# A change to a kernel

A Trainium2 kernel in Tile for eight cores. Each change is traced through the code before it is run; then its result is given, and at the end why.

## The inputs

From the reference program:

~~~python
D_MODEL = 1024
BATCH = 1
SEQ = 4096
DEPTH = 1
D_MIX = D_MODEL
HEAD_DIM = 64
N_HEADS = 8
N_KV_HEADS = 2
Q_PER_KV = N_HEADS // N_KV_HEADS
D_ATTN = N_HEADS * HEAD_DIM
D_KV = N_KV_HEADS * HEAD_DIM
WINDOW = 128
BLOCK = 128
N_GM_GROUPS = 8
GM_GROUP_DIM = 64
D_GM = N_GM_GROUPS * GM_GROUP_DIM
CHUNK = 128
D_IN = D_ATTN + 2 * D_KV + D_ATTN + 3 * D_GM
EPS = 1e-6
NEG_INF = -1e30
kernel_name = "hymba_style_bidir_attn_gmlp_hybrid"
_first_inputs = setup_float32
_narrow_inputs = setup_float32
_drawn_inputs = setup_float32
def setup_float32(seed: int = 0) -> dict:
    key = jax.random.key(0)
    ks = jax.random.split(key, 12)
    f32 = jnp.float32
    x = jax.random.normal(ks[0], (BATCH, SEQ, D_MODEL), f32)
    c = jax.random.normal(ks[1], (BATCH, D_MODEL), f32)
    w_ada = jax.random.normal(ks[2], (DEPTH, D_MODEL, 3 * D_MODEL), f32) * D_MODEL ** -0.5
    b_ada = jax.random.normal(ks[3], (DEPTH, 3 * D_MODEL), f32) * 0.02
    norm_gain = 1.0 + 0.01 * jax.random.normal(ks[4], (DEPTH, D_MODEL), f32)
    w_in = jax.random.normal(ks[5], (DEPTH, D_MODEL, D_IN), f32) * D_MODEL ** -0.5
    q_gain = 1.0 + 0.01 * jax.random.normal(ks[6], (DEPTH, HEAD_DIM), f32)
    k_gain = 1.0 + 0.01 * jax.random.normal(ks[7], (DEPTH, HEAD_DIM), f32)
    sink = jax.random.normal(ks[8], (DEPTH, N_HEADS), f32) * 0.5
    w_s = jax.random.normal(ks[9], (DEPTH, N_GM_GROUPS, CHUNK, CHUNK), f32) * (0.5 * CHUNK ** -0.5)
    b_s = 1.0 + 0.01 * jax.random.normal(ks[10], (DEPTH, N_GM_GROUPS, CHUNK), f32)
    w_out = jax.random.normal(ks[11], (DEPTH, D_MIX, D_MODEL), f32) * D_MIX ** -0.5
    return {"x": x, "c": c, "w_ada": w_ada, "b_ada": b_ada, "norm_gain": norm_gain,
            "w_in": w_in, "q_gain": q_gain, "k_gain": k_gain, "sink": sink,
            "w_s": w_s, "b_s": b_s, "w_out": w_out}
def setup_float32(seed=0):
    import zlib
    import numpy as np
    out = dict(_first_inputs(seed))
    spreads = {}
    factors = {'norm_gain': 8.0, 'q_gain': 8.0, 'k_gain': 8.0, 'sink': 8.0, 'b_s': 8.0}
    for name, (base, spread) in spreads.items():
        noise = np.random.default_rng([zlib.crc32(name.encode()), seed]).standard_normal(out[name].shape)
        drawn = base * np.exp(spread * noise) if base else spread * noise
        out[name] = __import__('jax').numpy.asarray(drawn.astype(out[name].dtype))
    for name, factor in factors.items():
        out[name] = (out[name] * factor).astype(out[name].dtype)
    return out
def setup_float32(seed=0):
    out = dict(_narrow_inputs(seed))
    wider = {'norm_gain': 3.51, 'q_gain': 6.61, 'k_gain': 7.17, 'b_s': 6.65}
    for name, times in wider.items():
        mean = out[name].mean()
        out[name] = (mean + times * (out[name] - mean)).astype(out[name].dtype)
    return out
def setup_float32(seed=0):
    import zlib
    import numpy as np
    out = dict(_drawn_inputs(seed))
    spreads = {}
    factors = {}
    for name, (base, spread) in spreads.items():
        noise = np.random.default_rng([zlib.crc32(name.encode()), seed]).standard_normal(out[name].shape)
        drawn = base * np.exp(spread * noise) if base else spread * noise
        out[name] = __import__('jax').numpy.asarray(drawn.astype(out[name].dtype))
    for name, factor in factors.items():
        out[name] = (out[name] * factor).astype(out[name].dtype)
    return out
def setup_inputs():
    return {k: jnp.asarray(v).astype(jnp.bfloat16) for k, v in setup_float32(0).items()}
~~~

## The kernel

This version passes the check below.

~~~python
import numpy as np
import ml_dtypes
from concourse import bass, mybir
from concourse import replica_groups as rg
BF = mybir.dt.bfloat16
F32 = mybir.dt.float32
AF = mybir.ActivationFunctionType
OP = mybir.AluOpType
AX = mybir.AxisListType
BNP = ml_dtypes.bfloat16
EPS = 1e-6
NEG = -1e30
CORES = ("core_a", "core_b", "hbm")
def input_shard_spec():
    return {"w_ada": (None, None, CORES), "b_ada": (None, CORES)}
def kernel(tc, ins, outs):
    nc = tc.nc
    x, c, w_ada, b_ada = ins["x"], ins["c"], ins["w_ada"], ins["b_ada"]
    norm_gain, w_in = ins["norm_gain"], ins["w_in"]
    q_gain, k_gain, sink = ins["q_gain"], ins["k_gain"], ins["sink"]
    w_s, b_s, w_out = ins["w_s"], ins["b_s"], ins["w_out"]
    out = outs[0]
    qi = np.arange(128)[:, None]
    ki = np.arange(384)[None, :]
    dist = np.abs(ki - 128 - qi).astype(np.float32)
    dist = np.where(dist <= 128, dist, np.float32(1e32)).astype(np.float32)
    dist_c = nc.inline_tensor(dist.astype(BNP))
    ident_c = nc.inline_tensor(np.eye(128).astype(BNP))
    edge = np.zeros((8, 256), np.float32)
    edge[0, :128] = -NEG
    edge[7, 128:] = -NEG
    edge_c = nc.inline_tensor(edge.astype(BNP))
    gsel = np.zeros((8, 3, 128), np.float32)
    for i in range(3):
        gsel[5 + i, i, :] = 1.0
    gsel_c = nc.inline_tensor(gsel.reshape(8, 384).astype(BNP))
    pid = nc.sync.partition_id()
    prv = (pid + 7) % 8
    nxt = (pid + 1) % 8
    with (
        tc.sbuf_pool(name="cst", bufs=1) as cst,
        tc.sbuf_pool(name="w2", bufs=2) as w2,
        tc.sbuf_pool(name="w3", bufs=3) as w3,
        tc.psum_pool(name="acc", bufs=4) as pacc,
        tc.psum_pool(name="psc", bufs=2) as psc,
        tc.psum_pool(name="ptr", bufs=2) as ptr,
    ):
        every = cst.tile([8, 384], F32, name="every")
        recv = cst.tile([128, 7, 4, 1024], BF, name="recv")
        with tc.collective(
            replica_groups=[list(range(8))], shared_outs=[every[:], recv[:]], sems=6
        ) as cc:
            negh = cst.tile([128, 8], F32, name="negh")
            nc.vector.memset(negh[:], -0.5)
            warm = w2.tile([128, 512], BF, tag="b1", name="warm")
            nc.vector.memset(warm[:], 0.0)
            wact = cst.tile([128, 8], F32, name="wact")
            nc.scalar.activation(out=wact[:], in_=negh[:], func=AF.Tanh)
            def rsqrt_(dst, src, add):
                n = dst.shape[-1]
                nc.gpsimd.tensor_scalar(out=dst, in0=src, scalar1=add, scalar2=None, op0=OP.add)
                nc.gpsimd.tensor_tensor(out=dst, in0=dst, in1=negh[:, 0:n], op=OP.pow)
            ident = cst.tile([128, 128], BF, name="ident")
            nc.scalar.dma_start(out=ident[:], in_=ident_c[:, :])
            crow = cst.tile([8, 128], BF, name="crow")
            wada = [w2.tile([128, 4, 384], BF, tag="pT", name=f"wada{i}") for i in range(2)]
            brow = cst.tile([1, 384], BF, name="brow")
            stg = cst.tile([10, 128], BF, name="stg")
            xt = [cst.tile([128, 1024], BF, name=f"x{b}") for b in range(6)]
            def xload(b):
                if b == 0:
                    src = x[0, bass.ds(prv * 512 + 384, 128), :]
                elif b == 5:
                    src = x[0, bass.ds(nxt * 512, 128), :]
                else:
                    src = x[0, bass.ds(pid * 512 + (b - 1) * 128, 128), :]
                nc.sync.dma_start(out=xt[b][:], in_=src)
            with tc.manual_schedule(engines={mybir.EngineType.SP}):
                nc.sync.dma_start(out=crow[:], in_=c[0, :].rearrange("(k p) -> k p", p=128))
                for i in range(2):
                    nc.sync.dma_start(
                        out=wada[i][:],
                        in_=w_ada[0, i * 512 : i * 512 + 512, :].rearrange("(k p) n -> p k n", p=128),
                    )
                nc.sync.dma_start(out=brow[:], in_=b_ada[:, :])
                for b in (1, 2, 3, 4):
                    xload(b)
                nc.sync.dma_start(out=stg[0:8, :], in_=norm_gain[0, :].rearrange("(k p) -> k p", p=128))
                for i, gsrc in enumerate((q_gain, k_gain)):
                    nc.sync.dma_start(
                        out=stg[8 + i : 9 + i, :].rearrange("o (r d) -> o r d", r=2),
                        in_=gsrc[:, :].unsqueeze(1).to_broadcast([1, 2, 64]),
                    )
            identf = cst.tile([8, 8], F32, name="identf")
            nc.vector.tensor_copy(out=identf[:], in_=ident[0:8, 0:8])
            wps = ptr.tile([128, 512], F32, tag="tr", name="wps")
            for i in range(7):
                nc.tensor.matmul(wps[:], warm[:, 0:128], warm[:], start=True, stop=True, skip_group_check=True)
            cps = ptr.tile([128, 8], BF, tag="tr", name="cps")
            nc.tensor.transpose(cps[:], crow[:], ident[0:8, 0:8])
            th = cst.tile([128, 8], F32, name="cth")
            nc.scalar.activation(out=th[:], in_=cps[:], func=AF.Tanh, scale=0.5)
            cond = cst.tile([128, 8], BF, name="cond")
            nc.vector.scalar_tensor_tensor(
                out=cond[:], in0=th[:], scalar=1.0, in1=cps[:], op0=OP.add, op1=OP.mult
            )
            aps = ptr.tile([128, 384], F32, tag="tr", name="aps")
            for k in range(8):
                nc.tensor.matmul(
                    aps[0:1, :], cond[:, k : k + 1], wada[k // 4][:, k % 4, :], start=(k == 0), stop=(k == 7)
                )
            mine = cst.tile([1, 384], F32, name="mine")
            nc.vector.scalar_tensor_tensor(
                out=mine[:], in0=aps[0:1, :], scalar=0.5, in1=brow[:], op0=OP.mult, op1=OP.add
            )
            inc = cc.remote_dma_broadcast_einops(
                every[:], mine[:], remote_sem=cc.sems[5], repeat="R p f -> S (R p) f"
            )
            cc.wait_inc(cc.sems[5], inc, acquire=[every[:]])
            def wload(name, c0, n):
                t = cst.tile([128, 8, n], BF, name=name)
                return t, w_in[0, :, c0 : c0 + n].rearrange("(k p) n -> p k n", p=128)
            with tc.manual_schedule(engines={mybir.EngineType.SP}):
                wkv, src = wload("wkv", 512, 256)
                nc.gpsimd.tensor_copy(out=wkv[0:1, 0, 0:1], in_=mine[0:1, 0:1])
                nc.sync.dma_start(out=wkv[:], in_=src)
                xload(0)
                xload(5)
                erow = cst.tile([128, 256], BF, name="erow")
                nc.gpsimd.memset(erow[:], 0.0)
                distf = cst.tile([128, 384], BF, name="distf")
                sinkb = cst.tile([128, 8], BF, name="sinkb")
                def wl(name, c0):
                    t, src = wload(name, c0, 512)
                    nc.sync.dma_start(out=t[:], in_=src)
                    return t
                wq = wl("wq", 0)
                nc.sync.dma_start(out=distf[:], in_=dist_c[:, :])
                nc.sync.dma_start(out=sinkb[:], in_=sink[0:1, :].to_broadcast([128, 8]))
                nc.sync.dma_start(out=erow[0:1, :], in_=edge_c[bass.ds(pid, 1), :])
                wvg = wl("wvg", 1792)
                wga = wl("wga", 768)
                wgg = wl("wgg", 2304)
                wu = wl("wu", 1280)
                ws = cst.tile([128, 8, 128], BF, name="ws")
                nc.sync.dma_start(out=ws[:], in_=w_s[0].rearrange("g t s -> t g s"))
                bsb = cst.tile([8, 128], BF, name="bsb")
                nc.sync.dma_start(out=bsb[:], in_=b_s[0])
                gself = cst.tile([8, 384], BF, name="gself")
                nc.sync.dma_start(out=gself[:], in_=gsel_c[:, :])
                wo = cst.tile([128, 8, 1024], BF, name="wo")
                nc.sync.dma_start(out=wo[:], in_=w_out[0].rearrange("(k p) n -> p k n", p=128))
            ssx = cst.tile([128, 6, 2], F32, name="ssx")
            rsx = cst.tile([128, 6], F32, name="rsx")
            hP = [cst.tile([128, 8, 256], BF, name=f"hP{i}") for i in range(3)]
            PAIRS = ((1, 2), (3, 4), (0, 5))
            raw = [[pacc.tile([128, 4, 2, 128], BF, tag="acc", name=f"raw{i}{h}") for h in range(2)] for i in range(2)]
            raw.append([psc.tile([128, 4, 2, 128], BF, tag="sc", name=f"raw2{h}") for h in range(2)])
            for pr, blks in enumerate(PAIRS):
                for i, b in enumerate(blks):
                    nc.scalar.activation(
                        out=hP[pr][:, 0:2, :].rearrange("p a b -> p (a b)"), in_=xt[b][:, 0:512],
                        func=AF.Square, accum_out=ssx[:, b, 0:1],
                    )
                    nc.vector.tensor_tensor_reduce(
                        out=hP[pr][:, 2:4, :].rearrange("p a b -> p (a b)"),
                        in0=xt[b][:, 512:1024], in1=xt[b][:, 512:1024], scale=1.0, scalar=1024 * EPS,
                        op0=OP.mult, op1=OP.add, accum_out=ssx[:, b, 1:2],
                    )
                    nc.gpsimd.tensor_tensor(
                        out=rsx[:, b : b + 1], in0=ssx[:, b, 0:1], in1=ssx[:, b, 1:2], op=OP.add
                    )
                    nc.gpsimd.tensor_tensor(
                        out=rsx[:, b : b + 1], in0=rsx[:, b : b + 1], in1=negh[:, 0:1], op=OP.pow
                    )
                    xh = w2.tile([128, 1024], BF, tag="b2", name=f"xh{b}")
                    nc.vector.tensor_scalar(
                        out=xh[:], in0=xt[b][:], scalar1=rsx[:, b : b + 1], scalar2=None, op0=OP.mult
                    )
                    for k in range(8):
                        nc.tensor.transpose(
                            raw[pr][k // 4][:, k % 4, i, :], xh[:, k * 128 : k * 128 + 128], ident[:]
                        )
            gps = ptr.tile([128, 10], BF, tag="tr", name="gps")
            nc.tensor.transpose(gps[:], stg[:], ident[0:10, 0:10])
            gcol = cst.tile([128, 10], F32, name="gcol")
            nc.vector.tensor_copy(out=gcol[:], in_=gps[:])
            kg = cst.tile([128, 1], F32, name="kg")
            nc.vector.scalar_tensor_tensor(
                out=kg[:], in0=gcol[:, 8:9], scalar=-8.0, in1=gcol[:, 9:10], op0=OP.mult, op1=OP.mult
            )
            ng32 = cst.tile([128, 8], F32, name="ng32")
            nc.vector.tensor_scalar(out=ng32[:], in0=gcol[:, 0:8], scalar1=32.0, scalar2=None, op0=OP.mult)
            cols = ptr.tile([128, 3, 8], F32, tag="tr", name="cols")
            for t in range(3):
                nc.tensor.transpose(cols[:, t, :], every[:, t * 128 : t * 128 + 128], identf[:])
            ada = cst.tile([128, 24], F32, name="ada")
            nc.vector.tensor_copy(out=ada[:].rearrange("p (r t) -> p t r", t=3), in_=cols[:])
            g32 = cst.tile([128, 8], F32, name="g32")
            nc.vector.scalar_tensor_tensor(
                out=g32[:], in0=ada[:, 8:16], scalar=1.0, in1=ng32[:], op0=OP.add, op1=OP.mult
            )
            for pr in range(3):
                for k in range(8):
                    sg_, sh_ = g32[:, k : k + 1], ada[:, k : k + 1]
                    so = raw[pr][k // 4][:, k % 4, :, :].rearrange("p b t -> p (b t)")
                    if k in (1, 4, 6):
                        nc.scalar.activation(out=hP[pr][:, k, :], in_=so, func=AF.Identity, scale=sg_, bias=sh_)
                    else:
                        nc.vector.tensor_scalar(
                            out=hP[pr][:, k, :], in0=so, scalar1=sg_, scalar2=sh_, op0=OP.mult, op1=OP.add
                        )
            def hblk(b, k):
                pr = 2 if b in (0, 5) else (b - 1) // 2
                i = PAIRS[pr].index(b)
                return hP[pr][:, k, i * 128 : i * 128 + 128]
            nbias = cst.tile([128, 8, 384], BF, name="nbias")
            for h in range(8):
                nc.vector.tensor_scalar(
                    out=nbias[:, h, :], in0=distf[:], scalar1=2.0 ** -(h + 1), scalar2=None, op0=OP.mult
                )
            e0 = cst.tile([128, 128], BF, name="e0")
            nc.gpsimd.memset(e0[:], 0.0)
            nc.gpsimd.memset(e0[0:1, :], 1.0)
            nsink = cst.tile([128, 8], F32, name="nsink")
            nc.vector.tensor_scalar(out=nsink[:], in0=sinkb[:], scalar1=-1.0, scalar2=None, op0=OP.mult)
            kTz = cst.tile([128, 2, 768], BF, name="kTz")
            nc.gpsimd.memset(kTz[64:128, 0, :], 0.0)
            nc.gpsimd.memset(kTz[0:64, 1, :], 0.0)
            vt = cst.tile([128, 6, 128], BF, name="vt")
            ssk = cst.tile([128, 3, 4], F32, name="ssk")
            rk = cst.tile([128, 3, 4], F32, name="rk")
            for pr, (ba, bb) in enumerate(((1, 2), (3, 4), (0, 5))):
                ps = pacc.tile([128, 2, 256], F32, tag="acc", name=f"kv{pr}")
                for i, b in enumerate((ba, bb)):
                    for k in range(8):
                        nc.tensor.matmul(ps[:, i, :], hblk(b, k), wkv[:, k, :], start=(k == 0), stop=(k == 7))
                sq = w2.tile([128, 2, 128], F32, tag="b2", name=f"ksq{pr}")
                nc.scalar.activation(out=sq[:], in_=ps[:, :, 0:128], func=AF.Square)
                nc.vector.tensor_reduce(
                    out=ssk[:, pr, :], in_=sq[:].rearrange("p i (g d) -> p (i g) d", d=64), axis=AX.X, op=OP.add
                )
                rsqrt_(rk[:, pr, :], ssk[:, pr, :], 64 * EPS)
                kh = w2.tile([128, 4, 64], BF, tag="b1", name=f"kh{pr}")
                for i, b in enumerate((ba, bb)):
                    nc.vector.tensor_tensor(
                        out=kh[:, 2 * i : 2 * i + 2, :],
                        in0=ps[:, i, 0:128].rearrange("p (g d) -> p g d", d=64),
                        in1=rk[:, pr, 2 * i : 2 * i + 2].unsqueeze(2).to_broadcast([128, 2, 64]),
                        op=OP.mult,
                    )
                    nc.scalar.activation(out=vt[:, b, :], in_=ps[:, i, 128:256], func=AF.Copy)
                    tp = ptr.tile([128, 128], BF, tag="tr", name=f"ktp{pr}{i}")
                    nc.tensor.transpose(tp[:], kh[:, 2 * i : 2 * i + 2, :].rearrange("p g d -> p (g d)"), ident[:])
                    for g in range(2):
                        nc.vector.tensor_scalar(
                            out=kTz[g * 64 : g * 64 + 64, g, b * 128 : b * 128 + 128],
                            in0=tp[g * 64 : g * 64 + 64, :], scalar1=kg[g * 64 : g * 64 + 64, :],
                            scalar2=None, op0=OP.mult,
                        )
            def proj(b, w, nm):
                ps = pacc.tile([128, 512], F32, tag="acc", name=f"{nm}{b}")
                for k in range(8):
                    nc.tensor.matmul(ps[:], hblk(b + 1, k), w[:, k, :], start=(k == 0), stop=(k == 7))
                return ps
            def rms(b, ps, nm):
                sq = w2.tile([128, 512], F32, tag="b2", name=f"{nm}sq{b}")
                nc.scalar.activation(out=sq[:], in_=ps[:], func=AF.Square)
                ss = w2.tile([128, 8], F32, tag="ss", name=f"{nm}ss{b}")
                r = w2.tile([128, 8], F32, tag="rr", name=f"{nm}rr{b}")
                nc.vector.tensor_reduce(
                    out=ss[:], in_=sq[:].rearrange("p (h d) -> p h d", d=64), axis=AX.X, op=OP.add
                )
                rsqrt_(r[:], ss[:], 64 * EPS)
                return r
            qTs, vns = [None] * 4, [None] * 4
            def q_stage(b):
                ps = proj(b, wq, "q")
                r = rms(b, ps, "q")
                qh = w2.tile([128, 4, 2, 64], BF, tag="b1", name=f"qh{b}")
                for g in range(2):
                    nc.vector.tensor_tensor(
                        out=qh[:, :, g, :],
                        in0=ps[:, g * 256 : g * 256 + 256].rearrange("p (j d) -> p j d", d=64),
                        in1=r[:, g * 4 : g * 4 + 4].unsqueeze(2).to_broadcast([128, 4, 64]),
                        op=OP.mult,
                    )
                tp = ptr.tile([128, 4, 128], BF, tag="tr", name=f"qtp{b}")
                for j in range(4):
                    nc.tensor.transpose(tp[:, j, :], qh[:, j, :, :].rearrange("p g d -> p (g d)"), ident[:])
                qTs[b] = w2.tile([128, 4, 128], BF, tag="qT", name=f"qT{b}")
                nc.scalar.activation(out=qTs[b][:], in_=tp[:], func=AF.Copy)
            def v_stage(b):
                ps = proj(b, wvg, "vg")
                r = rms(b, ps, "v")
                vns[b] = w2.tile([128, 512], BF, tag="vn", name=f"vn{b}")
                nc.vector.tensor_tensor(
                    out=vns[b][:].rearrange("p (h d) -> p h d", d=64),
                    in0=ps[:].rearrange("p (h d) -> p h d", d=64),
                    in1=r[:].unsqueeze(2).to_broadcast([128, 8, 64]),
                    op=OP.mult,
                )
            def silu2(b, w, nm):
                ps = proj(b, w, nm)
                t = w2.tile([128, 512], BF, tag="b1", name=f"th{nm}{b}")
                nc.scalar.activation(out=t[:], in_=ps[:], func=AF.Tanh, scale=0.5)
                sg = w2.tile([128, 512], BF, tag=f"sg{nm}", name=f"sg{nm}{b}")
                nc.vector.scalar_tensor_tensor(
                    out=sg[:], in0=t[:], scalar=1.0, in1=ps[:], op0=OP.add, op1=OP.mult
                )
                return sg
            def scores(b):
                pT = w2.tile([128, 8, 3, 128], BF, tag="pT", name=f"pT{b}")
                mn = w2.tile([128, 8], F32, tag="mn", name=f"mn{b}")
                sm = w2.tile([128, 8], F32, tag="sm", name=f"sm{b}")
                tp = None
                for h in range(8):
                    g, j = h // 4, h % 4
                    ps = psc.tile([128, 384], F32, tag="sc", name=f"sc{b}{h}")
                    edge_ = b in (0, 3)
                    nc.tensor.matmul(
                        ps[:], qTs[b][:, j, :], kTz[:, g, b * 128 : b * 128 + 384],
                        start=True, stop=not edge_, skip_group_check=True,
                    )
                    if edge_:
                        cs = 0 if b == 0 else 256
                        es = 0 if b == 0 else 128
                        nc.tensor.matmul(
                            ps[:, cs : cs + 128], e0[:], erow[:, es : es + 128],
                            start=False, stop=True, skip_group_check=True,
                        )
                    hs = slice(h, h + 1)
                    sc = w3.tile([128, 384], F32, tag="scs", name=f"scs{b}{h}")
                    nc.vector.tensor_tensor_reduce(
                        out=sc[:], in0=ps[:], in1=nbias[:, h, :], scale=1.0, scalar=nsink[:, hs],
                        op0=OP.add, op1=OP.min, accum_out=mn[:, hs],
                    )
                    p = w3.tile([128, 384], BF, tag="p", name=f"p{b}{h}")
                    nc.scalar.activation(
                        out=p[:], in_=sc[:], func=AF.Exp, scale=-1.0, bias=mn[:, hs], accum_out=sm[:, hs]
                    )
                    if h % 2 == 0:
                        tp = ptr.tile([128, 2, 3, 128], BF, tag="tr", name=f"ptp{b}{h}")
                    for kt in range(3):
                        nc.tensor.transpose(tp[:, h % 2, kt, :], p[:, kt * 128 : kt * 128 + 128], ident[:])
                    if h % 2 == 1:
                        nc.scalar.activation(out=pT[:, h - 1 : h + 1, :, :], in_=tp[:], func=AF.Copy)
                es_ = w2.tile([128, 8], F32, tag="es", name=f"es{b}")
                nc.vector.tensor_tensor(out=es_[:], in0=mn[:], in1=nsink[:], op=OP.subtract)
                nc.scalar.activation(out=es_[:], in_=es_[:], func=AF.Exp)
                nc.vector.tensor_tensor(out=sm[:], in0=sm[:], in1=es_[:], op=OP.add)
                rin = w2.tile([128, 8], F32, tag="rin", name=f"rin{b}")
                nc.vector.reciprocal(out=rin[:], in_=sm[:])
                return pT, rin
            def y_T(b, y, nm):
                tp = ptr.tile([128, 4, 128], BF, tag="tr", name=f"ytp{nm}{b}")
                for j in range(4):
                    nc.tensor.transpose(tp[:, j, :], y[:, j * 128 : j * 128 + 128], ident[:])
                yT = w2.tile([128, 4, 128], BF, tag=f"yT{nm}", name=f"yT{nm}{b}")
                nc.scalar.activation(out=yT[:], in_=tp[:], func=AF.Copy)
                return yT
            q_stage(0)
            v_stage(0)
            evb = cst.tile([8, 384], BF, name="evb")
            nc.vector.tensor_copy(out=evb[:], in_=every[:])
            gp = [pacc.tile([128, 512], F32, tag="acc", name=f"gate{i}") for i in range(2)]
            segs = [(0, 0, 128, 256), (1, 256, 0, 256), (1, 512, 256, 128), (2, 640, 0, 384)]
            for i, o0, c0, n in segs:
                hb, oo = o0 // 512, o0 % 512
                nc.tensor.matmul(
                    gp[hb][:, oo : oo + n], gself[:, i * 128 : i * 128 + 128], evb[:, c0 : c0 + n],
                    start=True, stop=True, skip_group_check=True,
                )
            gate = cst.tile([128, 1024], BF, name="gate")
            for i in range(2):
                nc.scalar.activation(out=gate[:, i * 512 : i * 512 + 512], in_=gp[i][:], func=AF.Copy, scale=0.5)
            wsT = cst.tile([128, 8, 128], BF, name="wsT")
            tp = ptr.tile([128, 8, 128], BF, tag="tr", name="wstp")
            for g in range(8):
                nc.tensor.transpose(tp[:, g, :], ws[:, g, :], ident[:])
            nc.scalar.activation(out=wsT[:], in_=tp[:], func=AF.Copy, scale=8.0)
            bps = ptr.tile([128, 8], BF, tag="tr", name="bps")
            nc.tensor.transpose(bps[:], bsb[:], ident[0:8, 0:8])
            bsT = cst.tile([128, 8], F32, name="bsT")
            nc.vector.tensor_copy(out=bsT[:], in_=bps[:])
            ob = []
            for b in range(4):
                pT, rin = scores(b)
                sga = silu2(b, wga, "ga")
                sgg = silu2(b, wgg, "gg")
                ps = proj(b, wu, "u")
                t2 = w2.tile([128, 512], BF, tag="t2", name=f"t2{b}")
                nc.vector.tensor_tensor(out=t2[:], in0=ps[:], in1=sgg[:], op=OP.mult)
                if b < 3:
                    q_stage(b + 1)
                    v_stage(b + 1)
                sv = pacc.tile([128, 8, 64], F32, tag="acc", name=f"sv{b}")
                for g in range(8):
                    nc.tensor.matmul(
                        sv[:, g, :], wsT[:, g, :], vns[b][:, g * 64 : g * 64 + 64],
                        start=True, stop=True, skip_group_check=True,
                    )
                t1 = w2.tile([128, 512], BF, tag="b1", name=f"t1{b}")
                nc.vector.tensor_tensor(
                    out=t1[:].rearrange("p (g e) -> p g e", e=64), in0=sv[:],
                    in1=bsT[:].unsqueeze(2).to_broadcast([128, 8, 64]), op=OP.add,
                )
                ygm = w2.tile([128, 512], BF, tag="y", name=f"ygm{b}")
                nc.vector.tensor_tensor(out=ygm[:], in0=t1[:], in1=t2[:], op=OP.mult)
                yTg = y_T(b, ygm, "g")
                o = pacc.tile([128, 8, 64], F32, tag="acc", name=f"o{b}")
                for h in range(8):
                    g = h // 4
                    for kt in range(3):
                        nc.tensor.matmul(
                            o[:, h, :], pT[:, h, kt, :], vt[:, b + kt, g * 64 : g * 64 + 64],
                            start=(kt == 0), stop=(kt == 2), skip_group_check=True,
                        )
                on = w2.tile([128, 512], BF, tag="b1", name=f"on{b}")
                nc.vector.tensor_tensor(
                    out=on[:].rearrange("p (h d) -> p h d", d=64), in0=o[:],
                    in1=rin[:].unsqueeze(2).to_broadcast([128, 8, 64]), op=OP.mult,
                )
                yat = w2.tile([128, 512], BF, tag="y", name=f"yat{b}")
                nc.vector.tensor_tensor(out=yat[:], in0=on[:], in1=sga[:], op=OP.mult)
                yTa = y_T(b, yat, "a")
                o_ = xt[b + 1]
                for n in range(2):
                    ns = slice(n * 512, n * 512 + 512)
                    ps = pacc.tile([128, 512], F32, tag="acc", name=f"op{b}{n}")
                    for i, k in enumerate((4, 5, 6, 7, 0, 1, 2, 3)):
                        yk = yTg[:, k - 4, :] if k >= 4 else yTa[:, k, :]
                        nc.tensor.matmul(ps[:], yk, wo[:, k, ns], start=(i == 0), stop=(i == 7))
                    og = w2.tile([128, 512], BF, tag="b1", name=f"og{b}{n}")
                    nc.vector.tensor_tensor(out=og[:], in0=ps[:], in1=gate[:, ns], op=OP.mult)
                    nc.vector.tensor_tensor(out=o_[:, ns], in0=og[:], in1=xt[b + 1][:, ns], op=OP.add)
                ob.append(o_)
            pieces = [(0, 0, 1024), (1, 0, 1024), (2, 0, 1024), (3, 0, 512), (3, 512, 512)]
            for arm in tc.SwitchCoreId(engines=[mybir.EngineType.Pool, mybir.EngineType.SP], n=128):
                rank = arm.logical % 8
                root = arm.logical - rank
                if rank == 0:
                    for i, (b, c0, n) in enumerate(pieces):
                        cs = slice(c0, c0 + n)
                        cc.wait_inc(cc.sems[i], 80, acquire=[recv[:, :, b, cs]])
                        nc.sync.dma_start(out=out[0, b * 128 : b * 128 + 128, cs], in_=ob[b][:, cs])
                        nc.sync.dma_start(
                            out=out[0, 512:4096, :].rearrange("(r q p) n -> p r q n", p=128, q=4)[:, :, b, cs],
                            in_=recv[:, :, b, cs],
                        )
                else:
                    src = rg.logical_to_physical_core_id(arm.logical)
                    dst = rg.logical_to_physical_core_id(root)
                    mask = rg.get_dma_mask_from_physical(src, dst)
                    for i, (b, c0, n) in enumerate(pieces):
                        cs = slice(c0, c0 + n)
                        cc.remote_dma(
                            recv[:, rank - 1, b, cs], ob[b][:, cs], remote_sem=cc.sems[i],
                            pid=dst % 8, routing_id=arm.pa.rid, dma_engine_mask=mask,
                        )
~~~

## The check

Each version is built for the chip and then run in the instruction-level simulator with its race detector on. The run must end, and the outputs must be finite and agree with the reference within bounds. A version can fail by a data race, a semaphore race, a deadlock, NaN or inf, wrong values, a read of memory that it has not written, or a refusal by the build. The simulator fills memory that was never written with NaN and refuses most reads of bytes that still belong to an earlier tile. Tile gives a tile its slot at its first write; tiles of one tag take their slots in the order in which the code first writes them, while other ready work may be reordered; a deadlock over slots is found when the kernel is built.

## Change 1, to the kernel above

~~~diff
--- before.py
+++ after.py
@@ -58,8 +58,9 @@
             nc.scalar.activation(out=wact[:], in_=negh[:], func=AF.Tanh)
             def rsqrt_(dst, src, add):
                 n = dst.shape[-1]
-                nc.gpsimd.tensor_scalar(out=dst, in0=src, scalar1=add, scalar2=None, op0=OP.add)
-                nc.gpsimd.tensor_tensor(out=dst, in0=dst, in1=negh[:, 0:n], op=OP.pow)
+                nc.gpsimd.scalar_tensor_tensor(
+                    out=dst, in0=src, scalar=add, in1=negh[:, 0:n], op0=OP.add, op1=OP.pow
+                )
             ident = cst.tile([128, 128], BF, name="ident")
             nc.scalar.dma_start(out=ident[:], in_=ident_c[:, :])
             crow = cst.tile([8, 128], BF, name="crow")
@@ -124,8 +125,6 @@
                 wkv, src = wload("wkv", 512, 256)
                 nc.gpsimd.tensor_copy(out=wkv[0:1, 0, 0:1], in_=mine[0:1, 0:1])
                 nc.sync.dma_start(out=wkv[:], in_=src)
-                xload(0)
-                xload(5)
                 erow = cst.tile([128, 256], BF, name="erow")
                 nc.gpsimd.memset(erow[:], 0.0)
                 distf = cst.tile([128, 384], BF, name="distf")
@@ -138,10 +137,12 @@
                 nc.sync.dma_start(out=distf[:], in_=dist_c[:, :])
                 nc.sync.dma_start(out=sinkb[:], in_=sink[0:1, :].to_broadcast([128, 8]))
                 nc.sync.dma_start(out=erow[0:1, :], in_=edge_c[bass.ds(pid, 1), :])
-                wvg = wl("wvg", 1792)
                 wga = wl("wga", 768)
+                xload(0)
+                xload(5)
                 wgg = wl("wgg", 2304)
                 wu = wl("wu", 1280)
+                wvg = wl("wvg", 1792)
                 ws = cst.tile([128, 8, 128], BF, name="ws")
                 nc.sync.dma_start(out=ws[:], in_=w_s[0].rearrange("g t s -> t g s"))
                 bsb = cst.tile([8, 128], BF, name="bsb")
@@ -167,12 +168,11 @@
                         in0=xt[b][:, 512:1024], in1=xt[b][:, 512:1024], scale=1.0, scalar=1024 * EPS,
                         op0=OP.mult, op1=OP.add, accum_out=ssx[:, b, 1:2],
                     )
-                    nc.gpsimd.tensor_tensor(
-                        out=rsx[:, b : b + 1], in0=ssx[:, b, 0:1], in1=ssx[:, b, 1:2], op=OP.add
-                    )
-                    nc.gpsimd.tensor_tensor(
-                        out=rsx[:, b : b + 1], in0=rsx[:, b : b + 1], in1=negh[:, 0:1], op=OP.pow
-                    )
+                    with tc.manual_schedule(engines={mybir.EngineType.Pool}):
+                        nc.gpsimd.scalar_tensor_tensor(
+                            out=rsx[:, b : b + 1], in0=ssx[:, b, 0:1], scalar=ssx[:, b, 1:2], in1=negh[:, 0:1],
+                            op0=OP.add, op1=OP.pow,
+                        )
                     xh = w2.tile([128, 1024], BF, tag="b2", name=f"xh{b}")
                     nc.vector.tensor_scalar(
                         out=xh[:], in0=xt[b][:], scalar1=rsx[:, b : b + 1], scalar2=None, op0=OP.mult
~~~

### Trace

1. The diff, in order.
 - `rsqrt_`: two Pool instructions become one `nc.gpsimd.scalar_tensor_tensor` over `dst`, `src`, `add`, `negh[:, 0:n]`. Buffers: `rk`/`ssk` and the `rr`/`ss` tags.
 - `xload(0)` and `xload(5)` leave the place after the `wkv` load. Buffers: `xt[0]`, `xt[5]`.
 - They reappear after `wga`, and `wvg` moves from before `wga` to after `wu`. SP queue order only.
 - In the pair loop, the Pool add and pow on `rsx` become one `scalar_tensor_tensor` with a `[128,1]` scalar, inside a `manual_schedule` on Pool.
 No PSUM tile, pool tag, collective semaphore or buffer size is altered.

2. Does the fused `rsqrt_` compute the same value? Before: `dst = src + add`, then `dst = dst ** negh`. After: op0 gives `src + add`, and op1 raises it to `negh`. The order (in0 op0 scalar) op1 in1 is the one the kernel uses elsewhere: `cond` is built as `(th + 1) * cps`. `negh` is filled by `nc.vector.memset(negh[:], -0.5)` over 8 columns. Key call: `rk[:, pr, :]` is `[128, 4]`, so n = 4, and `negh[:, 0:4]` and `ssk[:, pr, :]` are `[128, 4]`. Query and `vg` calls: n = 8, all `[128, 8]`. With `add = 64 * EPS`, the result is (ss + 64e-6)^-0.5 as before. The sum no longer visits SBUF between the two operations; it was fp32 there, so no narrower rounding appears.

3. Who writes the operands before this first read? For pr = 0, `ssk[:, 0, :]` is written by `nc.vector.tensor_reduce` of `sq`; `negh` by the Vector memset near the top. `rk` is wholly written by the new instruction and is no longer read by it, so no uninitialised destination is read. The old pair carried a Pool-to-Pool dependency through `dst`; removing it removes one ordering and one need for it together. The consumers, `kh`, `qh` and `vns`, read `rk` and `r` on Vector under the same names, which Tile tracks.

4. Are the operands legal for Pool? `ssk`, `ss`, `rk`, `r`, `ssx`, `rsx` and `negh` are SBUF tiles, fp32, all starting at partition 0. The Trainium skill's PSUM page forbids GpSimd any PSUM operand; none of these is in PSUM. Pool already runs `OP.pow` in `tensor_tensor` and `OP.add` in `tensor_scalar`. Whether the builder accepts the combined opcode with `pow` second is not printed, and the Trainium skill does not say. No printed line refuses it, though this remains the one legality point resting on the builder.

5. The `rsx` form. For b = 1: `ssx[:, 1, 0:1]` comes from ScalarE's `accum_out`; `ssx[:, 1, 1:2]` comes from Vector's `tensor_tensor_reduce`, seeded with `1024 * EPS`. The new instruction forms (ssx0 + ssx1)^-0.5. The seed supplies epsilon, so nothing is lost. The scalar is one fp32 per partition, as are in0, in1 and out: `[128, 1]`. For b = 3 and the last trip b = 5 the columns are 3 and 5 of 6, inside `ssx` `[128, 6, 2]` and `rsx` `[128, 6]`. Partition p reads and writes partition p, so the skill's warning about consecutive Pool instructions reading partitions of a different core is not met.

6. Does `manual_schedule` on Pool drop the waits for `ssx` from ScalarE and Vector? The existing SP blocks give the test: `nc.gpsimd.tensor_copy(out=wkv[0:1, 0, 0:1], in_=mine[0:1, 0:1])` is followed by the `wkv` DMA over the same bytes, and `erow[0:1, :]` is loaded over a Pool memset, all inside a manual block. Those overlaps need cross-engine waits, and the passing version has a race detector watching them. Manual ordering thus fixes placement while dependencies remain tracked. The Vector `xh` read of `rsx[:, b : b + 1]` after the block gets its dependency from the same tile history.

7. Can Pool's order and SP's order form a cycle? SP runs `wkv`, `wq`, `distf`, `sinkb`, `erow`, `wga`, x0, x5. The `wkv` DMA needs the Pool copy from `mine`; `erow` needs the Pool memset.
 - First pair, b = 1, 2: `xt[1]` and `xt[2]` were loaded in the first SP block, ahead of `wkv`, so these `rsx` instructions need no later SP load. If Pool places `rsx` for b = 1 before the copy, it finishes anyway.
 - Middle, b = 3, 4: also in the first block.
 - Last, b = 0, 5: these need x0 and x5, behind `wkv` and `erow` on SP, and hence the Pool copy and the `erow` memset. A cycle would require `rsx[0]` on Pool ahead of either. In the source both come earlier, and a scheduler that places ready work cannot place `rsx[0]` before x0 is placed, which follows them on SP. The copy depends only on `mine`, which depends on the first SP block. No cycle forms.

8. Does later arrival of x0 and x5 block a slot? `xt` tiles have separate names, in `cst` with one buffer each. The last pair uses `raw2` in both `sc` slots; scores first claim `sc` afterwards. The four `acc` slots hold `raw00` through `raw11`; `kv0` follows their release by the `hP` evacuation, which needs `g32` and `ada`, not x0. In `b2`, the order is xh1, xh2, xh3, xh4, xh0, xh5, `ksq0`: `ksq0` may wait for xh0's transposes, while x0's DMA waits for nothing from `ksq0`. The chain ends.

9. Does moving `wvg` expose a read before its write? `wvg` is assigned by `wl("wvg", 1792)` inside the block, before `v_stage` is called. The DMA writes all 128 by 8 by 512 elements, and `proj(0, wvg, "vg")` depends on it. `wvg` waits for no PE result that depends on it, so `v_stage(0)` merely starts later. The column starts 768, 2304, 1280 and 1792 stay with `wga`, `wgg`, `wu` and `wvg`.

10. Do the moved `xload` calls still read the right rows? `prv` and `nxt` are set once above: core 0 gives prv = 7, rows 3968 to 4095; core 7 gives nxt = 0, rows 0 to 127; core 3 gives rows 1408 to 1535 and 2048 to 2175. All stay within 4096. The wrapped halo rows are still masked by `erow`, whose load remains.

11. Weighing. Values are unchanged, moved loads keep their names and tracked consumers, and no slot or queue cycle is found. The riskiest new access is the Pool instruction on `rsx` under manual order, reading `ssx` from two other engines; the tracked overlap on `wkv` in the existing manual block is the line that closes it. The remaining doubt is builder acceptance of the fused Pool opcode with `pow`, which no printed line contradicts. The forecast is a pass.

Verdict before the run: it passes the check (chance of passing: 79 in 100).

### Result

The version was refused by the build.

~~~text
ValueError: I-233: Engine Pool is invalid for TensorScalarPtr instruction. Must be DVE. A scalar_tensor_tensor runs only on the Vector engine (DVE), and the compiler refuses the program. Use nc.vector.scalar_tensor_tensor
~~~

## Trying a fix

The build refuses Pool as the engine of a `TensorScalarPtr` instruction, the form that it gives `scalar_tensor_tensor`, and names the Vector engine as the only one allowed. The message quotes no source line. The change put two such calls on Pool: the fused add and pow in `rsqrt_`, used by keys, queries and `vg`, and the one that writes `rsx` in the pair loop. Before it, Pool ran only `tensor_scalar` and `tensor_tensor` there, and the other printed `scalar_tensor_tensor` calls are on `nc.vector`. Step 4 left exactly this legality open. A repair has to give both calls an allowed engine. Splitting them again would undo the fusion; `nc.vector` keeps one instruction each. The Pool `manual_schedule` around the `rsx` call then has no Pool instruction to place, so it goes.

~~~diff
--- before.py
+++ after.py
@@ -59,5 +59,5 @@
             def rsqrt_(dst, src, add):
                 n = dst.shape[-1]
-                nc.gpsimd.scalar_tensor_tensor(
+                nc.vector.scalar_tensor_tensor(
                     out=dst, in0=src, scalar=add, in1=negh[:, 0:n], op0=OP.add, op1=OP.pow
                 )
@@ -169,9 +169,8 @@
                         op0=OP.mult, op1=OP.add, accum_out=ssx[:, b, 1:2],
                     )
-                    with tc.manual_schedule(engines={mybir.EngineType.Pool}):
-                        nc.gpsimd.scalar_tensor_tensor(
-                            out=rsx[:, b : b + 1], in0=ssx[:, b, 0:1], scalar=ssx[:, b, 1:2], in1=negh[:, 0:1],
-                            op0=OP.add, op1=OP.pow,
-                        )
+                    nc.vector.scalar_tensor_tensor(
+                        out=rsx[:, b : b + 1], in0=ssx[:, b, 0:1], scalar=ssx[:, b, 1:2], in1=negh[:, 0:1],
+                        op0=OP.add, op1=OP.pow,
+                    )
                     xh = w2.tile([128, 1024], BF, tag="b2", name=f"xh{b}")
                     nc.vector.tensor_scalar(
~~~

No `scalar_tensor_tensor` remains on Pool, so the refusal has no source left. Operands are fp32 SBUF tiles starting at partition 0, and the values are unchanged. The same tiles and dependencies remain, now with Vector as writer of `rsx`, `rk` and `r`. The new risk is `OP.pow` as second operation on Vector, which no printed line shows, and a fault in the moved loads that the refusal hid. Neither looks likely, since no tag or slot is added. Chance of passing: 88 in 100.

The patched version stopped with an error in the simulator.

~~~text
concourse.bass_interp.WorkerFailure: Worker process crashed during simulation: 1 (exit code 1), 2 (exit code 1), 3 (exit code 1), 4 (exit code 1), 5 (exit code 1), 6 (exit code 1), 7 (exit code 1), 8 (exit code 1)
Worker 1 raised NotImplementedError: DVE TensorScalarPtr wait:S[Activation_88]>=3 out=[dt.float32@rsx_219_set+1:[[6, 128], [1, 1]]] in=[dt.float32@ssx_218_set+2:[[12, 128], [1, 1]], dt.float32@ssx_218_set+3:[[12, 128], [1, 1]], dt.float32@negh_123_set:[[8, 128], [1, 1]]] op0=AluOpType.add reverse0=False op1=AluOpType.pow reverse1=False apply_transpose=False is_tensor_scalar_addr=False is_scalar_tensor_tensor=True is_tensor_tensor_scan=False negate_second_output=False  update:S[DVE_88]++1 layer=timed_kernel: pow has no VectorE implementation on trn2 (neuron-cc rejects it); use GpSimd
(The other workers' errors are in this exception's `raised`, and on stderr.)
~~~

### A second try, on top of the first

The first patch fell short: the refusal over Pool is gone, and the engine that it chose meets a second limit. Worker 1 stops at the Vector `TensorScalarPtr` that writes `rsx_219_set+1`, column 1 of 6, from `ssx_218_set+2` and `ssx_218_set+3`: the `rsx` call for b = 1. The message says that `pow` has no VectorE implementation on trn2 and points to GpSimd. The call in `rsqrt_` also uses `OP.pow` on Vector and would meet the same limit next. Thus `scalar_tensor_tensor` may run only on Vector and `pow` only on Pool, so this fusion has no engine at either place. A repair that keeps `pow` has to leave it on Pool in another opcode. The add and the `tensor_tensor` pow of the passing version do so; the Pool manual block and the moved loads were not the fault and stay.

~~~diff
--- before.py
+++ after.py
@@ -59,7 +59,6 @@
             def rsqrt_(dst, src, add):
                 n = dst.shape[-1]
-                nc.vector.scalar_tensor_tensor(
-                    out=dst, in0=src, scalar=add, in1=negh[:, 0:n], op0=OP.add, op1=OP.pow
-                )
+                nc.gpsimd.tensor_scalar(out=dst, in0=src, scalar1=add, scalar2=None, op0=OP.add)
+                nc.gpsimd.tensor_tensor(out=dst, in0=dst, in1=negh[:, 0:n], op=OP.pow)
             ident = cst.tile([128, 128], BF, name="ident")
             nc.scalar.dma_start(out=ident[:], in_=ident_c[:, :])
@@ -169,8 +168,11 @@
                         op0=OP.mult, op1=OP.add, accum_out=ssx[:, b, 1:2],
                     )
-                    nc.vector.scalar_tensor_tensor(
-                        out=rsx[:, b : b + 1], in0=ssx[:, b, 0:1], scalar=ssx[:, b, 1:2], in1=negh[:, 0:1],
-                        op0=OP.add, op1=OP.pow,
-                    )
+                    with tc.manual_schedule(engines={mybir.EngineType.Pool}):
+                        nc.gpsimd.tensor_tensor(
+                            out=rsx[:, b : b + 1], in0=ssx[:, b, 0:1], in1=ssx[:, b, 1:2], op=OP.add
+                        )
+                        nc.gpsimd.tensor_tensor(
+                            out=rsx[:, b : b + 1], in0=rsx[:, b : b + 1], in1=negh[:, 0:1], op=OP.pow
+                        )
                     xh = w2.tile([128, 1024], BF, tag="b2", name=f"xh{b}")
                     nc.vector.tensor_scalar(
~~~

All four Pool instructions are forms that the passing version already ran, with the same operands, so both the build's refusal and the missing `pow` are gone. What is new against that version is the manual order on Pool and the later place of `xt[0]`, `xt[5]` and `wvg` on the SP queue. Pool's last `rsx` pair waits for loads that need only earlier Pool work, so a cycle is unlikely. No slot count or tile size differs. Chance of passing: 90 in 100.

The patched version passed the check.

The run confirms that with both fused calls split the build accepts the program and the simulator finishes within bounds; it was not run on a chip. The patch cures the fault at both printed places. It gives up the fusion of add and pow in `rsqrt_` and in the pair loop, and keeps the Pool manual block and the moved loads. No run tested either hunk alone, so neither is proven separately.

## Why change 1 failed

Legality is decided for the opcode, the engine and the operator together. By the build's message, `scalar_tensor_tensor` belongs to the Vector engine whatever its operators; by the simulator's message, `pow` is not available on that engine on trn2. Before the change the split forms kept `pow` on Pool in `tensor_tensor`, clear of both limits.

On a chip. The build refuses this version, so no program exists and nothing reaches a chip.

The trace in hindsight. Step 4 went wrong. It wrote "Whether the builder accepts the combined opcode with `pow` second is not printed" and "No printed line refuses it", then let the absence of a rule carry the forecast. It also offered Pool's `pow` in `tensor_tensor` and add in `tensor_scalar` as support, though neither shows that another opcode is allowed there.

The printed code held a warning: before the change every `scalar_tensor_tensor` (`cond`, `mine`, `kg`, `g32`, `sg`) is on `nc.vector`, and every `OP.pow` is on `nc.gpsimd` in `tensor_tensor`. The original `rsqrt_` split add and pow into two Pool instructions. That pattern suggests both limits without proving either.

Step 11 named the builder's acceptance as the remaining doubt but ranked the `ssx` read under manual order as riskiest. The patched version keeps that manual block and the moved loads and passes, which supports in the simulator the conclusions of steps 6 to 10.

To carry over. When a change fuses instructions into one, check that one engine allows both the fused opcode and each of its operators. `scalar_tensor_tensor` runs only on the Vector engine, and `pow` has no Vector implementation on trn2, so on trn2 `scalar_tensor_tensor` cannot carry `pow`. The add and `pow` as two Pool instructions are the form that passed here; no run tried another fused opcode.
